# A change to a kernel

A Trainium2 kernel in raw Bass. Each change is traced through the code before it is run; then its result is given, and at the end why.

## The inputs

From the reference program:

~~~python
D_MODEL = 1024
BATCH = 1
SEQ = 128
DEPTH = 1
DEC_BATCH = 1
DEC_SEQ = 512
PAST_LEN = 128
GRID_W = 64
N_BRANCH = 4
BRANCH_WIDTH = D_MODEL // 4
FT_GROUPS = 4
FT_GROUP = BRANCH_WIDTH // FT_GROUPS
RW_HEAD = 64
RW_HEADS = BRANCH_WIDTH // RW_HEAD
RW_LORA_W = 32
RW_LORA_A = 32
RW_LORA_G = 64
RW_GN_EPS = 64e-5
GLA_HEADS = 4
GLA_DV = BRANCH_WIDTH // GLA_HEADS
GLA_DK = GLA_DV // 2
GLA_KEY_WIDTH = GLA_HEADS * GLA_DK
GLA_RANK = 16
GLA_TAU = 16.0
GLA_CHUNK = 64
CONV_W = 3
N_EXPERTS = 64
EXPERT_FF = 256
SHARED_FF = 256
TOP_K = 8
N_GROUPS = 8
TOPK_GROUPS = 4
ROUTED_SCALE = 2.5
MOE_BLOCK = 128
NORM_EPS = 1e-6
IN_SIZES = (BRANCH_WIDTH,
            BRANCH_WIDTH, BRANCH_WIDTH, BRANCH_WIDTH,
            2 * RW_LORA_W, 2 * RW_LORA_A, RW_LORA_G,
            GLA_KEY_WIDTH, GLA_KEY_WIDTH, BRANCH_WIDTH,
            2 * GLA_RANK, BRANCH_WIDTH,
            BRANCH_WIDTH, BRANCH_WIDTH, BRANCH_WIDTH,
            N_BRANCH * D_MODEL)
~~~

The reference program's inputs, by name, type and shape:

~~~text
x_prompt: float32 [1, 128, 1024]
x_sample: float32 [1, 512, 1024]
state_rwkv: float32 [1, 1, 2, 4, 64, 64]
state_gla: float32 [1, 1, 2, 4, 32, 64]
c: float32 [1, 1024]
c_ctx: float32 [1024]
w_mod: float32 [1, 1024, 6144]
b_mod: float32 [1, 6144]
g_norm_mix: float32 [1, 1024]
g_norm_ffn: float32 [1, 1024]
w_in: float32 [1, 1024, 6880]
rw_w0: float32 [1, 2, 256]
rw_w_up: float32 [1, 2, 32, 256]
rw_a0: float32 [1, 2, 256]
rw_a_up: float32 [1, 2, 32, 256]
rw_g_up: float32 [1, 64, 256]
rw_k_k: float32 [1, 256]
rw_k_a: float32 [1, 256]
rw_r_k: float32 [1, 4, 64]
rw_ln_w: float32 [1, 256]
rw_ln_b: float32 [1, 256]
gla_a_up: float32 [1, 2, 16, 128]
gla_a_b: float32 [1, 2, 128]
gla_norm: float32 [1, 256]
conv_w: float32 [1, 3, 256]
w_branch: float32 [1, 4, 256, 1024]
w_out: float32 [1, 1024, 1024]
w_router: float32 [1, 1024, 64]
b_router: float32 [1, 64]
we_gate: float32 [1, 64, 1024, 256]
we_up: float32 [1, 64, 1024, 256]
we_down: float32 [1, 64, 256, 1024]
ws_gate: float32 [1, 1024, 256]
ws_up: float32 [1, 1024, 256]
ws_down: float32 [1, 256, 1024]
g_final: float32 [1024]
~~~

## The kernel

This version passes the check below. Parts that the changes do not touch are left out, as marked.

~~~python
from contextlib import ExitStack
import numpy as np
import concourse.bass as bass
from concourse import mybir
F32, U32, I32 = mybir.dt.float32, mybir.dt.uint32, mybir.dt.int32
ALU = mybir.AluOpType
ACT = mybir.ActivationFunctionType
AX = mybir.AxisListType
P = 128
D = 1024
KD = D // P
T_LAT, T_CTX = 512, 128
T = T_LAT + T_CTX
# ... lines 14 to 23 left out
GA = 64
# ... lines 25 to 28 left out
(IDENT, HEADS, LT, GT, LE, GE, LEV_F, LEV_B) = (0, 1, 2, 3, 4, 5, 6, 13)
(ONES, GBLK, C_END) = (20, 21, 23)
CHUNK = P // 2
NQ = T // CHUNK
(IDENT64, LT64, GT64, LE64, GE64, LEV_F64, LEV_B64, N_MASK) = (0, 1, 2, 3, 4, 5, 11, 17)
class Chain:
    def __init__(self, eng, sem):
        self.eng, self.sem, self.base, self.k = eng, sem, 0, 0
    def link(self, ins):
        ins.then_inc(self.sem, 1)
        self.k += 1
        self.eng.wait_ge(self.sem, self.base + self.k)
    def laps(self, n, per):
        return _Laps(self, n, per)
# ... lines 43 to 62 left out
class Tools:
# ... lines 64 to 76 left out
    def sem(self, name):
        self.used.append(self.nc.alloc_semaphore(f"{self.stage}_{name}"))
        return self.used[-1]
    def sems(self, *names):
        return [self.sem(n) for n in names]
    def ring(self, name, n):
        return [self.sem(f"{name}{i}") for i in range(n)]
def norm_and_project(nc, m):
# ... lines 85 to 87 left out
    with Tools(nc, "norm_and_project") as a:
# ... lines 89 to 116 left out
        with nc.Block() as block:
            @block.sync
            def _(sp):
# ... lines 120 to 127 left out
                sp.dma_start(m.const[:, 0:P], m.constants[:, 0:P]).then_inc(ident_in, 16)
# ... lines 129 to 141 left out
                sp.dma_start(m.const[:, P:], m.constants[:, P:]).then_inc(const_in, 16)
# ... lines 143 to 363 left out
        for lo, hi in ((0, 512), (512, T)):
# ... lines 365 to 367 left out
def project_and_prepare(nc, m, r):
    C0 = -float(np.exp(-0.5))
    KK_AT, ZW, ZA, GATE_AT, BONUS_AT = (10, 0), ((10, 1), (12, 1)), ((11, 0), (13, 0)), (17, 0), (17, 1)
    with Tools(nc, "rwkv_prepare") as a:
# ... lines 372 to 387 left out
        with nc.Block() as block:
# ... lines 389 to 507 left out
            def _(pe):
                def low_rank(d, first):
                    at = first + 32 * d
# ... lines 511 to 555 left out
def rwkv_scan(nc, m, r):
    NL, C = len(LEVELS) - 2, CHUNK
# ... lines 558 to 563 left out
    with Tools(nc, "rwkv_scan") as a:
# ... lines 565 to 573 left out
        Snat, Sout, step = two("Snat", [P, 2, C]), two("Sout", [P, 2, C]), two("step", [P, 2, NQ])
        ps = [a.ps(f"ps_scan{d}", [P, 4, 512]) for d in range(2)]
        sem2 = lambda n: [a.sem(f"{n}_{d}") for d in range(2)]
# ... lines 577 to 593 left out
        with nc.Block() as block:
            @block.sync
            def _(sp):
                sp.dma_start(masks[:].rearrange("p n t -> p (n t)"), m.rwkv_masks).then_inc(masks_in, 16)
# ... lines 598 to 634 left out
            def _(pe):
                ident = lambda par: m.const[rows(par), C * par:C * par + C]
                def tokens(d, ap, q):
# ... lines 638 to 686 left out
                def turn(k):
                    src, dst, lo, hi = turns[k]
# ... lines 689 to 691 left out
                    for q in range(lo, hi):
                        for c in range(2):
                            for par in range(2):
                                at = (q - lo) * 2 * C + c * C
# ... lines 696 to 757 left out
                def turned_states(d, src, done):
                    for c in range(2):
                        for par in range(2):
                            mm = pe.matmul(ps[d][rows(par), 3, c * C:(c + 1) * C], src[d][rows(par), c], ident(par),
# ... lines 762 to 811 left out
            def _(act):
# ... lines 813 to 818 left out
                def copy_turn(k):
                    src, dst, lo, hi = turns[k]
                    d, b = banks_of_turn[k % 4]
                    act.wait_ge(turned, k + 1)
                    act.activation(dst[:, lo:hi, :], ps[d][:, b, 0:(hi - lo) * 2 * C].rearrange(
# ... lines 824 to 871 left out
            def _(dve):
                def gates(d, n):
                    i = min(chunk(d, n), chunk(d, n + 1))
                    return step[d][:, :, i:i + 1].to_broadcast([P, 2, C])
# ... lines 876 to 917 left out
                for d in range(2):
                    dve.tensor_mul(step[d][:, :, 0:NQ - 1], r.mid[d][:, :, 0:NQ - 1], r.mid[d][:, :, 1:NQ]
# ... lines 920 to 941 left out
def rwkv(nc, m):
    spare = lambda lo, n: m.proj[:, lo:lo + n, :].rearrange("p a t -> p (a t)")
# ... lines 944 to 963 left out
def gla_and_merge(nc, m):
# ... lines 965 to 969 left out
    cs = lambda n: m.const[:, n * P:(n + 1) * P]
# ... lines 971 to 978 left out
    with Tools(nc, "gla_and_merge") as a:
# ... lines 980 to 992 left out
        S = [late[:, 4 * T + d * BW:4 * T + (d + 1) * BW] for d in range(2)]
# ... lines 994 to 1009 left out
        w_in, ahead = a.ring("wm_in", 2), a.sem("out_ahead")
# ... lines 1011 to 1020 left out
        with nc.Block() as block:
            @block.sync
            def _(sp):
                for d in range(2):
                    lo = GA + 32 * d
                    sp.dma_start(up[lo:lo + 16, :], m.gla_a_up[0, d]).then_inc(up_in, 16)
                def tile(f):
# ... lines 1028 to 1038 stand in the diff
                        define(at, min(step, to_define - at))
                        at += step
                    if f == 2:
# ... lines 1042 to 1060 left out
                sp.wait_ge(rows_defined, 16 * -(-to_define // step))
# ... lines 1062 to 1091 left out
            def _(pe):
                def half_tile(f, h):
# ... lines 1094 to 1102 left out
                    for k in range(5 * h, 5 * h + 5):
# ... lines 1104 to 1109 left out
                        for lo, hi in ((0, 512), (512, T)):
                            if k < KD:
                                mm = pe.matmul(logit(b)[:, lo:hi], w[:, f % 2, k * P:(k + 1) * P], hT[:, k, lo:hi],
                                               start=(k == 0), stop=(k == KD - 1))
                            else:
                                mm = pe.matmul(drive(b)[:, lo:hi], w[:, f % 2, k * P:(k + 1) * P],
                                               m.branch[:, 2 * n + k - KD, lo:hi], start=(k == KD), stop=(k == KD + 1))
# ... lines 1117 to 1151 left out
                for j in range(2 * NF):
# ... lines 1153 to 1159 left out
                    if j == 2:
                        pe.wait_ge(up_in, 32)
                        pe.wait_ge(y_ready, 3)
                        for d in range(2):
                            at = slice(GA + 32 * d, GA + 32 * d + 16)
                            for lo, hi in ((0, 512), (512, T)):
                                mm = pe.matmul(wide[:, d, lo:hi], up[at, :], pr[at, GDGA, lo:hi], start=True, stop=True)
                        mm.then_inc(up_mm, 1)
                    if j == 3:
                        pe.wait_ge(x_out, 2)
                        for t in range(NT):
                            for c in range(2):
                                mm = pe.transpose(work[:, (2 * t + c) * P:(2 * t + c + 1) * P],
                                                  pr[:, GV + c, t * P:(t + 1) * P], m.const[:, 0:P])
# ... lines 1174 to 1176 left out
                    if j == TURN_AT:
                        pe.wait_ge(prods, 2)
                        pe.wait_ge(copied, NR)
                        for d in range(2):
                            for t in range(NT):
                                mm = pe.transpose(work[:, (NT * d + t) * P:(NT * d + t + 1) * P],
                                                  kd[:, d, t * P:(t + 1) * P], m.const[:, 0:P])
# ... lines 1184 to 1191 left out
            def _(act):
                ch = Chain(act, act_chain)
# ... lines 1194 to 1213 left out
                def turned(to, mm, out):
                    act.wait_ge(mm, 1)
                    for lo in range(0, 2 * T, 512):
                        hi = min(lo + 512, 2 * T)
                        act.activation(to[:, lo:hi], work[:, lo:hi], ACT.Copy).then_inc(out, 1)
# ... lines 1219 to 1254 left out
            def _(dve):
                ch = Chain(dve, dve_chain)
                mask = m.const[:, GBLK * P:(GBLK + 2) * P]
# ... lines 1258 to 1283 left out
                def start(n):
# ... lines 1285 to 1289 left out
                    at = w - 1 if d == 0 else w
                    dve.tensor_sub(diff[n % BUF].rearrange("p (n w) -> p n w", w=2 * w), c,
                                   c[:, :, at:at + 1].to_broadcast([P, T // (2 * w), 2 * w])).then_inc(from_mid, 1)
# ... lines 1293 to 1307 left out
                def copy(n):
# ... lines 1309 to 1313 left out
                    for d in dirs:
                        hold = asks(cs(IDENT if li is None else (LEV_F, LEV_B)[d] + li).bitcast(U32), n)
# ... lines 1316 to 1402 left out
N_EXP, N_GRP, TOP_K, TOP_G, FF = 64, 8, 8, 4, 256
STRIP, PARTS = 32, T // 32
QUADS = N_EXP // 4
MIN_BLOCKS, MAX_BLOCKS, MAX_ROUNDS = T * TOP_K // P, 174, 44
IDX_BLOCKS = MAX_BLOCKS + 2
# ... lines 1408 to 1412 left out
(C_IOTA, C_P, C_TOK, C_REV, C_REV_P, C_LANE, C_LIMIT, C_EVEN, C_TURN, C_J, C_EDGE, C_EDGE_MORE, C_SIZE, C_SIZE_MORE,
 C_TURN_SIZE, C_DONE, C_FIRST, C_FIRST_MORE, C_CAP, C_LAST) = np.cumsum(
# ... lines 1415 to 1417 left out
class Room:
    def __init__(self, *regions):
        self.regions, self.used = regions, [0] * len(regions)
    def take(self, shape, dt=F32):
        n = int(np.prod(shape[1:]))
        at = next(i for i, r in enumerate(self.regions) if self.used[i] + n <= r.shape[1])
        ap = self.regions[at][:, self.used[at]:self.used[at] + n]
        self.used[at] += n
# ... lines 1426 to 1431 left out
def place_experts(m):
# ... lines 1433 to 1436 left out
    part = lambda at, n: free[:, at:at + n]
# ... lines 1438 to 1440 left out
    m.exp_sg, m.exp_hs, m.exp_hsT = (pairs(part(6 * D + 2 * FF * n, 2 * FF)) for n in range(3))
    m.wide = part(6 * D + 6 * FF, 4 * P).rearrange("p (j e) -> p j e", e=N_EXP)
    beyond = flat(m.proj[:])[:, KD * D + NT * D:]
# ... lines 1444 to 1449 stand in the diff
    m.shared_sg, m.shared_hs, m.shared_hsT = part(0, FF), pairs(part(FF, 2 * FF)), pairs(part(3 * FF, 2 * FF))
    m.list_f = part(5 * FF, 4 * P).rearrange("p (g q j) -> p g q j", g=4, q=4)
    m.list_u = part(5 * FF + 4 * P, P).bitcast(U32)
def output_and_route(nc, m):
    with Tools(nc, "output_and_route") as a:
# ... lines 1455 to 1469 left out
        idx_u, idx_g, eq_g = room.take([P, 8], U32), room.take([P, 8]), room.take([P, TOP_G, N_GRP])
# ... lines 1471 to 1474 left out
        addr_u, tok_u = room.take([P, NT, 8], U32), room.take([P, NT], U32)
        no_token = room.take([P, N_EXP * T // P], U32)
# ... lines 1477 to 1497 left out
        ps_gu, ps_y = a.ps("ps_gu", [P, 2 * FF]), a.ps("ps_y", [P, D])
        (w_in, r_in, mix_mm, mix_out, sq_ok, ms_ok, rms_ok, h2_ok, h2_store, turned, h2T_ok, r_mm, r_out, gu_mm, sig_ok,
         hs_ok, hs_turned, hsT_ok, y_mm, y_out, m_ok, pos_mm, pos_ok, zeroed, list_zero, addr_ok, scattered, cnt_mm,
         tab_ok, tab_store, tab_in, e_chain, quarters_ok, move_ok, move_mm, row_ok, row_mm) = a.sems(*(f"e_{n}" for n in (
            "w_in", "r_in", "mix_mm", "mix_out", "sq_ok", "ms_ok", "rms_ok", "h2_ok", "h2_store", "turned", "h2T_ok", "r_mm",
            "r_out", "gu_mm", "sig_ok", "hs_ok", "hs_turned", "hsT_ok", "y_mm", "y_out", "m_ok", "pos_mm", "pos_ok",
            "zeroed", "list_zero", "addr_ok", "scattered", "cnt_mm", "tab_ok", "tab_store", "tab_in", "chain",
# ... lines 1505 to 1507 left out
        given = lambda at, n: rc[:, at:at + n]
        ident, ones, before = (m.const[:, n * P:(n + 1) * P] for n in (IDENT, ONES, LT))
        row = lambda ap, n: ap.unsqueeze(1).to_broadcast([P, n, ap.shape[1]])
        with nc.Block() as block:
            @block.sync
            def _(sp):
# ... lines 1514 to 1524 left out
                for t in range(NT):
                    sp.wait_ge(quarters_ok, t + 1)
# ... lines 1527 to 1537 stand in the diff
                pool.memset(no_token[:], T).then_inc(zeroed, 1)
                pool.wait_ge(zeroed, 1)
                pool.dma_start(m.list_dram.rearrange("(p n) a -> p (n a)", p=P), no_token[:]).then_inc(list_zero, 16)
# ... lines 1541 to 1548 left out
                def scatter(t):
                    pool.wait_ge(addr_ok, t + 1)
                    for j in range(TOP_K):
                        pool.indirect_dma_start(
                            m.list_dram, bass.IndirectOffsetOnAxis(ap=addr_u[:, t, j:j + 1], axis=0),
# ... lines 1554 to 1564 left out
                for g in range(4):
                    pool.indirect_dma_start(m.list_u[:, g * STRIP:(g + 1) * STRIP], None,
                                            m.list_dram.rearrange("(r p) c -> r (p c)", p=STRIP),
                                            bass.IndirectOffsetOnAxis(ap=m.list_row[:, g:g + 1], axis=0)).then_inc(list_in, 16)
            @block.tensor
            def _(pe):
# ... lines 1571 to 1577 left out
                def turn(t):
# ... lines 1579 to 1581 left out
                    for k in range(KD):
                        mm = pe.transpose(ps_t[:, k * P:(k + 1) * P], h2[:, t % 2, k::KD], ident)
# ... lines 1584 to 1591 left out
                def gate_up(t):
                    pe.wait_ge(hs_ok, t)
                    for k in range(KD):
                        mm = pe.matmul(ps_gu[:].rearrange("p (c n) -> p c n", c=2), h2T[t][:, k, :],
# ... lines 1596 to 1603 left out
                def down(t):
                    pe.wait_ge(hs_ok, t + 1)
                    pe.wait_ge(h2T_ok, NT)
                    for k in range(2):
                        mm = pe.transpose(ps_t[:, k * P:(k + 1) * P], hs[:, t % 2, k * P:(k + 1) * P], ident)
# ... lines 1609 to 1643 left out
            def _(act):
# ... lines 1645 to 1658 left out
                def gate(t):
                    act.wait_ge(gu_mm, t + 1)
                    act.wait_ge(hs_ok, t)
                    act.activation(sg[:], ps_gu[:, 0:FF], ACT.Sigmoid).then_inc(sig_ok, 1)
# ... lines 1663 to 1678 left out
            def _(dve):
                ch = Chain(dve, e_chain)
# ... lines 1681 to 1698 left out
                def silu(t):
# ... lines 1700 to 1702 left out
                    ch.link(dve.tensor_mul(hs[:, t % 2, :], sg[:], ps_gu[:, 0:FF]))
                    dve.tensor_mul(hs[:, t % 2, :], hs[:, t % 2, :], ps_gu[:, FF:]).then_inc(hs_ok, 1)
# ... lines 1705 to 1736 left out
                def places(t):
# ... lines 1738 to 1742 left out
                    ch.link(dve.scalar_tensor_tensor(out=addr[:, t, :], in0=idx_e[:, t, :], scalar=float(T),
# ... lines 1744 to 1766 left out
                ch.link(dve.scalar_tensor_tensor(out=key[:], in0=cnt[:], scalar=float(N_EXP), in1=given(C_REV, N_EXP),
                                                 op0=ALU.mult, op1=ALU.add))
                ch.link(dve.tensor_mul(tmp[:], cnt[:], ident[:, 0:N_EXP]))
                ch.link(dve.tensor_reduce(cnt_p[:], tmp[:], AX.X, ALU.add))
                ch.link(dve.scalar_tensor_tensor(out=key_p[:], in0=cnt_p[:], scalar=float(N_EXP), in1=given(C_REV_P, 1),
                                                 op0=ALU.mult, op1=ALU.add))
                ch.link(dve.tensor_scalar(hit[:], key[:], key_p[:], None, ALU.is_gt))
# ... lines 1774 to 1780 left out
                ch.link(dve.tensor_tensor(over[:], by(by_rank[:, 0:1, :], 4, N_EXP),
                                          given(C_LIMIT, 4 * N_EXP).rearrange("p (r e) -> p r e", r=4), ALU.is_gt))
# ... lines 1783 to 1790 left out
                ch.link(dve.scalar_tensor_tensor(out=blocks[:], in0=large[:], scalar=float(ROUND_SMALL), in1=rounds[:],
# ... lines 1792 to 1803 left out
                ch.link(dve.scalar_tensor_tensor(out=inside[:, 0:2], in0=turn[:], scalar=-float(ROUND_LARGE), in1=inside[:, 0:2],
# ... lines 1805 to 1814 left out
                ch.link(dve.scalar_tensor_tensor(out=rank[:], in0=slot[:], scalar=float(QUADS), in1=by(quad[:].unsqueeze(2), 3, 4),
# ... lines 1816 to 1826 left out
                ch.link(dve.scalar_tensor_tensor(out=list_row8[:], in0=by(turn[:].unsqueeze(2), 2, 4), scalar=float(LARGE[0]),
                                                 in1=list_row8[:], op0=ALU.mult, op1=ALU.add))
                ch.link(dve.tensor_scalar(list_row8[:], list_row8[:], 0.0, float(PARTS - 1), ALU.max, ALU.min))
                ch.link(dve.scalar_tensor_tensor(out=list_row8[:], in0=found[:, 0:2, :], scalar=float(PARTS), in1=list_row8[:],
# ... lines 1831 to 1834 left out
                ch.link(dve.scalar_tensor_tensor(out=before_round[:], in0=inside[:, 2:3], scalar=float(ROUND_LARGE),
# ... lines 1836 to 1842 left out
                ch.link(dve.tensor_scalar(c(N_LARGE), c(N_LARGE), float(QUADS), None, ALU.subtract))
                ch.link(dve.tensor_scalar(c(N_SMALL), half[:], -1.0, float(QUADS // 2), ALU.mult, ALU.add))
# ... lines 1845 to 1852 left out
                by_slot = lambda at: given(at, 4 * QUADS).rearrange("p (j g) -> p j g", j=4)
# ... lines 1854 to 1858 left out
                for n, of in enumerate((flat(first), given(C_CAP, N_EXP))):
                    ch.link(dve.tensor_mul(tmp[:], of, hit[:]))
                    ch.link(dve.tensor_reduce(of_expert[:, n:n + 1], tmp[:], AX.X, ALU.add))
                    last = dve.tensor_scalar(diag2[:, n, :], ident[:, 0:N_EXP], of_expert[:, n:n + 1], float(STRIP), ALU.mult,
# ... lines 1863 to 1866 left out
                        ch.link(last)
                silu(2)
                ch.link(dve.tensor_copy(m.iota_e, iota_e))
# ... lines 1870 to 1875 stand in the diff
    RING, ON_PE, LAPS = TOP_K, 5, 2
    room = Room(m.slots)
    rows = room.take([P, LAPS, RING, D])
# ... lines 1879 to 1898 left out
    def on_gpsimd(pool):
        rows_ready(pool)
        for n in range(NT * TOP_K):
# ... lines 1902 to 1906 left out
            pool.indirect_dma_start(rows[:, t % LAPS, j, :], None, m.y_dram,
                                    bass.IndirectOffsetOnAxis(ap=m.y_row[:, t, j:j + 1], axis=0)
# ... lines 1909 to 1927 left out
    def on_vector(dve):
        rows_ready(dve)
        ch = Chain(dve, chain)
        def diagonals(t):
            dve.tensor_mul(diag[:, t % 2], m.const[:, 0:P].unsqueeze(1).to_broadcast([P, ON_PE, P]),
# ... lines 1933 to 1960 left out
def experts(nc, m):
    Q = 4
    with Tools(nc, "experts") as a:
        w_gu, w_dn, idx_all, list_f = m.w_gu, m.w_dn, m.idx_all, m.list_f
# ... lines 1965 to 1970 stand in the diff
        gathered, xT_ok, sig_ok, mul_ok, hs_ok, hs_turned, hsT_ok, y_store = (a.ring(f"b_{n}", 2) for n in (
            "gathered", "xT_ok", "sig_ok", "mul_ok", "hs_ok", "hs_turned", "hsT_ok", "y_store"))
        gu_in, dn_in = a.ring("b_gu_in", SLOTS), a.ring("b_dn_in", SLOTS)
# ... lines 1974 to 1976 left out
        laps = lambda eng: count(eng, N_LAPS, MIN_BLOCKS // 2, MAX_BLOCKS // 2)
        last_lap = lambda eng: count(eng, LAST_LAP, MIN_BLOCKS // 2 - 1, MAX_BLOCKS // 2 - 1)
        ident = m.const[:, 0:P]
        pool_done, list_turn, list_ok = a.sems("b_pool_done", "b_list_turn", "b_list_ok")
        list2_in, list2_ok, list2_turn, y_chain = a.sems("b_list2_in", "b_list2_ok", "b_list2_turn", "b_y_chain")
        pos8, at_row, at_cap, turns3 = m.pos8, *(a.sb(n, [P, NT, TOP_K]) for n in ("at_row", "at_cap", "turns3"))
        HALF2 = IDX_BLOCKS - P
        s_gu_mm, s_sig, s_mul, s_hs_ok, s_turned, s_hsT_ok, s_y_mm, s_y_out = a.sems(
            "s_gu_mm", "s_sig", "s_mul", "s_hs_ok", "s_turned", "s_hsT_ok", "s_y_mm", "s_y_out")
        def entry(eng, row, c, low, top):
            return eng.value_load(m.table[0:1, bass.ds(TAB * row + c, 1)], min_val=low, max_val=top)
# ... lines 1988 to 1992 left out
        sum_sync, sum_gpsimd, sum_tensor, sum_scalar, sum_vector = combine(
            a, m, (ps_y[:], flat(ps_gu[:])), rows_ready)
        with nc.Block() as block:
            @block.sync
            def _(sp):
                total = laps(sp)
                of = lambda ap, e: ap[0][bass.ds(e, 1)]
                def expert(v, s):
                    return entry(sp, v, V_EXPERT + s, 0, N_EXP - 1)
                def done(v, s):
                    return entry(sp, v, V_DONE + s, 1, MAX_BLOCKS)
# ... lines 2004 to 2020 left out
                for b in range(2):
                    sp.sem_inc(hsT_ok[b], 1)
                for c in range(2):
                    sp.sem_inc(y_half_ok[c][1], 1)
# ... lines 2025 to 2045 left out
                for b in range(2):
                    sp.wait_ge(y_store[b], 16 * total)
                sp.sem_inc(all_stored, 1)
                sum_sync(sp)
            @block.gpsimd
            def _(pool):
                pool.memset(m.zero[:], 0.0).then_inc(pool_done, 1)
                n = laps(pool)
                for g in range(Q):
                    pool.indirect_dma_start(m.list_u[:, g * STRIP:(g + 1) * STRIP], None,
                                            m.list_dram.rearrange("(r p) c -> r (p c)", p=STRIP),
                                            bass.IndirectOffsetOnAxis(ap=m.list_row[:, Q + g:Q + g + 1], axis=0)
# ... lines 2058 to 2064 stand in the diff
                                     ).then_inc(pool_done, 1)
                    pool.wait_ge(pool_done, 4 * i + 2 * b + 2)
                    pool.tensor_add(tick[:], m.zero[:], m.zero[:]).then_inc(pool_done, 1)
                    for g in range(Q):
# ... lines 2069 to 2079 stand in the diff
                for b in range(2):
                    gather(b, 0)
# ... lines 2082 to 2098 stand in the diff
            @block.tensor
# ... lines 2100 to 2105 stand in the diff
                    for k in range(KD):
                        mm = pe.matmul(ps_sgu[:], m.merged[:, k, t * P:(t + 1) * P], w_gu[:, SHARED, k // 4, :, k % 4, :],
                                       start=(k == 0), stop=(k == KD - 1))
                    mm.then_inc(s_gu_mm, 1)
                def shared_down(t):
                    pe.wait_ge(s_hs_ok, t - 2)
                    pe.wait_ge(s_hsT_ok, t - 2)
                    for k in range(2):
                        mm = pe.transpose(ps_st[:, k, :], m.shared_hs[:, t % 2, k * P:(k + 1) * P], ident)
# ... lines 2115 to 2126 left out
                shared_down(4)
                pe.wait_ge(list2_ok, 1)
                pe.wait_ge(s_hs_ok, 2)
# ... lines 2130 to 2135 stand in the diff
                    at = at if at in ([0], [0, 2]) else list(range(Q))
                    return [(slots[g], g * STRIP, (at + [Q])[n + 1] * STRIP) for n, g in enumerate(at)]
                def turn_hs(b, lap):
                    pe.wait_ge(hs_ok[b], lap)
                    for k in range(2):
                        mm = pe.transpose(ps_gu[:, b, k * P:(k + 1) * P], hs[:, b, k * P:(k + 1) * P], ident)
                    mm.then_inc(hs_turned[b], 1)
                def down(b, lap, slots, arrivals):
# ... lines 2144 to 2146 left out
                    for c in range(2):
                        pe.wait_ge(y_half_ok[c][1 - b], lap)
                        for k in range(2):
                            for s, lo, hi in tiles(slots):
                                mm = pe.matmul(ps_y[lo:hi, c * 512:(c + 1) * 512], hsT[:, b, k * P + lo:k * P + hi],
                                               w_dn[:, s, k, c * 512:(c + 1) * 512], start=(k == 0), stop=(k == 1))
                        mm.then_inc(y_mm, 1)
                def gate_up(b, lap, slots, arrivals, before):
# ... lines 2155 to 2158 left out
                    for k in range(KD):
                        if before and k == KD - 2:
                            turn_hs(*before[0:2])
                        for s, lo, hi in tiles(slots):
                            mm = pe.matmul(ps_gu[lo:hi, b, :].rearrange("p (c n) -> p c n", c=2), xT[:, b, k, lo:hi],
                                           w_gu[:, s, k // 4, :, k % 4, :], start=(k == 0), stop=(k == KD - 1))
                    mm.then_inc(gu_mm, 1)
                def rounds(sizes, many, lap, v):
# ... lines 2167 to 2169 left out
                    for n in range(per * many):
                        arrivals = 32 * v + 32 * (n // per + 1)
                        slots = of_strip[n % per * Q:(n % per + 1) * Q]
                        at = lap + (n // 2 + 1)
                        gate_up(n % 2, at, slots, arrivals, before)
                        if before:
                            down(*before)
                        before = n % 2, at, slots, arrivals
# ... lines 2178 to 2180 left out
                lap_small, r_small = count(pe, LAP_SMALL, 4, MAX_BLOCKS // 2), count(pe, N_LARGE, 2, MAX_ROUNDS)
# ... lines 2182 to 2187 left out
            def _(act):
                n = laps(act)
                def gate(b, i):
                    act.wait_ge(gu_mm, 2 * i + b + 1)
                    act.activation(sg[:, b, :], ps_gu[:, b, 0:FF], ACT.Sigmoid).then_inc(sig_ok[b], 1)
                def copy_y(b, i):
                    act.wait_ge(y_mm, 4 * i + 2 * b + 2)
                    act.wait_ge(y_store[b], 16 * i)
                    act.activation(y[:, b, 512:D], ps_y[:, 512:D], ACT.Copy).then_inc(y_half_ok[1][b], 1)
                def copy_hs(b, i):
                    act.wait_ge(hs_turned[b], i + 1)
                    act.activation(hsT[:, b, :], ps_gu[:, b, 0:FF], ACT.Copy).then_inc(hsT_ok[b], 1)
# ... lines 2200 to 2210 left out
                def shared_down(t):
                    act.wait_ge(s_turned, t - 1)
                    act.activation(m.shared_hsT[:, t % 2, :], ps_st[:].rearrange("p k t -> p (k t)"), ACT.Copy
# ... lines 2214 to 2232 left out
            def _(dve):
                n = laps(dve)
                dve.wait_ge(list_turn, 1)
# ... lines 2236 to 2241 stand in the diff
                    dve.transpose(xT[:, b].rearrange("p k (g j) -> p k g j", g=Q),
                                  xg[:, b, :].rearrange("p (g k i) -> p k g i", g=Q, k=KD)).then_inc(xT_ok[b], 1)
                def swish(b, i):
                    dve.wait_ge(sig_ok[b], i + 1)
                    dve.wait_ge(hs_turned[b], i)
                    dve.tensor_mul(hs[:, b, :], sg[:, b, :], ps_gu[:, b, 0:FF]).then_inc(mul_ok[b], 1)
                    dve.wait_ge(mul_ok[b], i + 1)
                    dve.tensor_mul(hs[:, b, :], hs[:, b, :], ps_gu[:, b, FF:]).then_inc(hs_ok[b], 1)
                def copy_y(b, i):
                    dve.wait_ge(y_mm, 4 * i + 2 * b + 1)
                    dve.wait_ge(y_store[b], 16 * i)
                    dve.tensor_copy(y[:, b, 0:512], ps_y[:, 0:512]).then_inc(y_half_ok[0][b], 1)
                def lap(i):
                    swish(0, i)
                    copy_y(1, i - 1)
                    turn_x(0, i + 1)
# ... lines 2258 to 2264 stand in the diff
                        [P, TOP_K, N_EXP]), ALU.is_equal))
                    for n, to in enumerate((at_row, at_cap)):
                        ch.link(dve.tensor_mul(m.product, m.wide, row(m.first_cap[:, n, :])))
                        ch.link(dve.tensor_reduce(to[:, t, :], m.product, AX.X, ALU.add))
                def rows_done():
                    ch.link(dve.tensor_add(at_row[:], at_row[:], pos8))
                    ch.link(dve.tensor_tensor(turns3[:], at_cap[:], pos8, ALU.is_le))
                    for r in (2, 3):
                        ch.link(dve.scalar_tensor_tensor(out=m.product[:, 0:NT, 0:TOP_K], in0=at_cap[:], scalar=float(r), in1=pos8,
                                                         op0=ALU.mult, op1=ALU.is_le))
                        ch.link(dve.tensor_add(turns3[:], turns3[:], m.product[:, 0:NT, 0:TOP_K]))
                    ch.link(dve.scalar_tensor_tensor(out=at_cap[:], in0=at_cap[:], scalar=float(ROUND_LARGE * P), in1=turns3[:],
# ... lines 2277 to 2286 left out
                for b in range(2):
                    dve.wait_ge(gathered[b], 16 * Q)
# ... lines 2289 to 2300 stand in the diff
                swish(1, 0)
                copy_y(0, 0)
                rows_of(1)
# ... lines 2304 to 2325 left out
def trunk_kernel(nc, dram):
    m = Stage()
    m.cond, m.lora, m.vectors, m.w_mix = (
        dram["cond"], dram["lora"], dram["vectors"], dram["w_mix"])
    m.w_merge, m.constants, m.route_constants, m.dft_channel = (
        dram["w_merge"], dram["constants"], dram["route_constants"], dram["dft_channel"])
    m.dft_lat, m.dft_ctx, m.x_prompt, m.x_sample = (
        dram["dft_lat"], dram["dft_ctx"], dram["x_prompt"], dram["x_sample"])
    m.state_rwkv, m.state_gla, m.w_mod, m.b_mod = (
        dram["state_rwkv"], dram["state_gla"], dram["w_mod"], dram["b_mod"])
    m.g_norm_mix, m.g_norm_ffn, m.rw_g_up, m.gla_a_up = (
        dram["g_norm_mix"], dram["g_norm_ffn"], dram["rw_g_up"], dram["gla_a_up"])
    m.w_out, m.w_router, m.b_router, m.we_gate = (
        dram["w_out"], dram["w_router"], dram["b_router"], dram["we_gate"])
    m.we_up, m.we_down, m.ws_gate, m.ws_up = (
# ... lines 2341 to 2347 stand in the diff
    m.mod_dram = scratch("mod_dram", [2, 6, D])
    m.hT_dram = scratch("hT_dram", [P, KD, T])
    m.h2_dram = scratch("h2_dram", [T, D])
    m.list_dram = scratch("list_dram", [N_EXP * T, 1], U32)
    m.tab_dram = scratch("tab_dram", [MAX_ROUNDS, TAB], I32)
    m.y_dram = scratch("y_dram", [MAX_BLOCKS * P, D])
    with Tools(nc, "trunk_kernel") as whole:
        m.const = whole.sb("const", [P, C_END * P])
        m.vec = whole.sb("vec", [P, N_VEC])
        m.zero = whole.sb("zero", [P, 1])
        with ExitStack() as branch_life:
# ... lines 2359 to 2373 left out
            m.y_row = whole.sb("y_row", [P, NT, TOP_K], U32)
            m.list_row = whole.sb("list_row", [P, 8], U32)
# ... lines 2376 to 2383 left out
def constants():
    i, j = np.meshgrid(np.arange(P), np.arange(P), indexing="ij")
# ... lines 2386 to 2393 left out
    out = np.concatenate([b.astype(np.float32) for b in blocks], axis=1)
    assert out.shape[1] == C_END * P
    return out
def rwkv_masks():
    i, j = np.meshgrid(np.arange(P) % CHUNK, np.arange(CHUNK), indexing="ij")
    blocks = [i == j, i < j, i > j, i <= j, i >= j]
    for h in LEVELS[:-1]:
        blocks.append((i // (2 * h) == j // (2 * h)) & (i % (2 * h) < h) & (j % (2 * h) >= h))
    for h in LEVELS[:-1]:
        blocks.append((i // (2 * h) == j // (2 * h)) & (i % (2 * h) >= h) & (j % (2 * h) < h))
    out = np.concatenate([b.astype(np.float32) for b in blocks], axis=1)
    assert out.shape[1] == N_MASK * CHUNK
    return out
def fourier_constants():
    k = np.arange(64)
    one = np.exp(-2j * np.pi * np.outer(k, k) / 64)
    ch = np.kron(np.eye(2), one)
    channel = np.concatenate([ch.real, -ch.imag], axis=1)
    grid = np.kron(np.exp(-2j * np.pi * np.outer(np.arange(8), np.arange(8)) / 8), one) / np.sqrt(8 * 64 * 64)
    seq = np.exp(-2j * np.pi * np.outer(np.arange(P), np.arange(P)) / P) / np.sqrt(P * 64)
    lat = np.stack([grid.real, grid.imag], axis=0).reshape(2, 4, P, T_LAT).transpose(2, 1, 0, 3)
    ctx = np.stack([seq.real, seq.imag], axis=1)
    f = lambda v: np.ascontiguousarray(v.astype(np.float32))
    return f(channel), f(lat), f(ctx)
def pack_inputs(v):
    w = v["w_in"][0].reshape(P, KD, -1)
    zeros = lambda n: np.zeros((P, KD, n), np.float32)
    cols = lambda a, n: w[:, :, a:a + n]
    mix = np.concatenate([cols(0, 1152), cols(1152, 64), cols(1728, 16), zeros(16), cols(1744, 16), zeros(16),
                          cols(1216, 512), cols(1760, 1024)], axis=2)
# ... lines 2424 to 2426 left out
    merge = np.concatenate([merge, branch], axis=3).reshape(KD * NB, P, (KD + 2) * P)
    col = lambda a: a.reshape(-1, P).T
    vectors = np.concatenate([col(v[n][0]) for n in (
        "rw_w0", "rw_a0", "rw_k_k", "rw_k_a", "rw_r_k", "rw_ln_w", "rw_ln_b", "gla_a_b", "gla_norm", "conv_w")]
                             + [np.arange(P, dtype=np.float32)[:, None] // 32], axis=1)
    cond = np.stack([v["c_ctx"].reshape(P, KD), v["c"].reshape(P, KD)], axis=2)
# ... lines 2433 to 2439 stand in the diff
    each = lambda v: np.repeat(v, QUADS).tolist()
    large, small = np.array(LARGE), np.array(SMALL)
    ends, starts = (lambda v: np.cumsum(v)[:-1]), (lambda v: np.cumsum(v) - v)
    limits = each(STRIP * small) + sum((each(STRIP * large * r) for r in (1, 2, 3)), [])
    out = np.concatenate([row(*range(N_EXP)), p, p + P * np.arange(NT)[None], row(*range(N_EXP - 1, -1, -1)), N_EXP - 1 - p,
# ... lines 2445 to 2447 left out
                          row(*small[:-1]), row(*(large - small)[:-1]), row(*np.diff(large)),
                          row(*-(-np.cumsum(small) // 4)), row(*each(starts(small))), row(*each(starts(large) - starts(small))),
                          row(*each(large))], axis=1).astype(np.float32)
    assert ((-(-np.cumsum(large) // 4)) == -(-np.cumsum(small) // 4) + 1).all()
# ... lines 2452 to 2458 left out
def kernel(**inputs):
    import concourse.bacc as bacc
    from concourse.bass_utils import run_bass_kernel_spmd
    v = {name: np.asarray(a) for name, a in inputs.items()}
    arrays = {name: np.ascontiguousarray(v[name]) for name in _INS}
# ... lines 2464 to 2468 left out
    dram = {name: nc.dram_tensor(name, a.shape, mybir.dt.from_np(a.dtype), kind="ExternalInput").ap()
            for name, a in arrays.items()}
    for name, shape in _OUTS:
        dram[name] = nc.dram_tensor(name, shape, F32, kind="ExternalOutput").ap()
    trunk_kernel(nc, dram)
    r = run_bass_kernel_spmd(nc, [arrays], core_ids=[0])
    return tuple(r.results[0][name] for name, _ in _OUTS)
~~~

## The check

Each version is built for the chip and then run in the instruction-level simulator with its race detector on. The run must end, and the outputs must be finite and agree with the reference within bounds. A version can fail by a data race, a semaphore race, a deadlock, NaN or inf, wrong values, a read of memory that it has not written, or a refusal by the build. The simulator fills memory that was never written with NaN and refuses most reads of bytes that still belong to an earlier tile.

## Change 1, to the kernel above

~~~diff
--- before.py
+++ after.py
@@ -1028,11 +1028,11 @@
                     n, i = TILES[f]
                     sp.wait_ge(done, f - 1)
                     sp.dma_start(w[:, f % 2, :], m.w_merge[i * NB + n]).then_inc(w_in[f % 2], 16)
-                unused = m.y_dram[MIN_BLOCKS * P:, :].rearrange("(r p) d -> p r d", p=P)
+                unused = m.y_dram.rearrange("(r p) d -> p r d", p=P)
                 def define(r, n):
                     sp.dma_start(unused[:, r:r + n, :], m.const[:, 0:D].unsqueeze(1).to_broadcast([P, n, D])
                                  ).then_inc(rows_defined, 16)
-                to_define, step, at = MAX_BLOCKS - MIN_BLOCKS, 6, 0
+                to_define, step, at = MAX_BLOCKS, 8, 0
                 for f in range(2, NF):
                     tile(f)
                     if f >= 4 and f not in range(DENSE + 5, DENSE + 9) and at < to_define:
@@ -1444,6 +1444,11 @@
     m.idx_all = beyond[:, 0:4 * IDX_BLOCKS].bitcast(U32).rearrange("p (r g) -> p r g", g=4)
     m.pos8 = beyond[:, 4 * IDX_BLOCKS:4 * IDX_BLOCKS + NT * TOP_K].rearrange("p (t j) -> p t j", t=NT)
     extra = m.extra[:]
+    levels = m.const[:, LEV_F * P:ONES * P]
+    m.row_base = levels[:, 512:512 + IDX_BLOCKS]
+    m.no_row = levels[:, 768:768 + IDX_BLOCKS]
+    m.y_idx = levels[:, 1024:1024 + IDX_BLOCKS].bitcast(U32)
+    m.list_c, m.y_at = levels[:, 1280:1280 + P], levels[:, 1500:1502].bitcast(U32)
     m.product = extra[:, 0:TOP_K * N_EXP].rearrange("p (j e) -> p j e", e=N_EXP)
     m.iota_e, m.first_cap = extra[:, 512:512 + N_EXP], extra[:, 576:576 + 2 * N_EXP].rearrange("p (c e) -> p c e", c=2)
     m.idx_e = extra[:, 704:704 + NT * TOP_K].rearrange("p (t j) -> p t j", t=NT)
@@ -1527,11 +1532,12 @@
                     if t >= 1:
                         sp.wait_ge(h2_store, 16 * t)
                     sp.dma_start(m.h2_dram[t * P:(t + 1) * P, :], h2_quarters[:, t % 2, :]).then_inc(h2_store, 16)
+                sp.dma_start(m.row_base, m.row_base_in).then_inc(tab_in, 16)
                 sp.wait_ge(tab_ok, 1)
                 sp.dma_start(m.tab_dram, tab[0:MAX_ROUNDS, :]).then_inc(tab_store, 16)
                 sp.wait_ge(tab_store, 16)
                 sp.dma_start(m.table[:], m.tab_dram.rearrange("b c -> (b c)").unsqueeze(0)).then_inc(tab_in, 16)
-                sp.wait_ge(tab_in, 16)
+                sp.wait_ge(tab_in, 32)
                 sp.wait_ge(h2_store, 16 * NT)
             @block.gpsimd
             def _(pool):
@@ -1870,6 +1876,7 @@
                 dve.wait_ge(row_mm, 1)
                 ch.link(dve.tensor_copy(m.first_cap, ps_r[:, 256:256 + 2 * N_EXP].rearrange("p (c e) -> p c e", c=2)))
                 dve.wait_ge(list_in, 64)
+                ch.link(dve.tensor_copy(m.list_c, m.list_u))
                 ch.link(dve.tensor_copy(m.list_f, m.list_u.rearrange("p (g j) -> p g j", g=4).unsqueeze(2).to_broadcast(
                     [P, 4, 4, P // 4])))
 def combine(a, m, ps, rows_ready):
@@ -1965,6 +1972,7 @@
         xg, xT, y, sg, hs, hsT = m.exp_xg, m.exp_xT, m.exp_y, m.exp_sg, m.exp_hs, m.exp_hsT
         idx = a.sb("idx_b", [P, 2, Q], U32)
         tick = a.sb("tick", [P, 1])
+        y_at, at_done = m.y_at, a.sem("b_at_done")
         ps_sgu, ps_st, ps_sy = a.ps("ps_shared_gu", [P, 2, FF]), a.ps("ps_shared_t", [P, 2, P]), a.ps("ps_shared_y", [P, D])
         ps_gu = a.ps("ps_gu_b", [P, 2, 2 * FF])
         ps_y = a.ps("ps_y_b", [P, D])
@@ -2058,7 +2066,6 @@
                                             ).then_inc(list2_in, 16)
                 pool.wait_ge(list_ok, 1)
                 quarters = m.h2_dram.rearrange("t (q c) -> (t q) c", q=Q)
-                y_blocks = m.y_dram.rearrange("(r p) d -> r p d", p=P)
                 def gather(b, i):
                     pool.wait_ge(pool_done, 4 * i + 2 * b + 1)
                     pool.tensor_copy(idx[:, b, :], idx_all[:, bass.ds(2 * i + b, 1), :].rearrange("p a g -> p (a g)")
@@ -2069,11 +2076,15 @@
                         pool.indirect_dma_start(xg[:, b, g * D // Q:(g + 1) * D // Q], None, quarters,
                                                 bass.IndirectOffsetOnAxis(ap=idx[:, b, g:g + 1], axis=0),
                                                 bounds_check=Q * T - 1, oob_is_err=False).then_inc(gathered[b], 16)
-                def store(b, i, made):
+                pool.sem_inc(at_done, 8)
+                def store(b, i, made, lap2):
                     for c in range(2):
                         pool.wait_ge(y_half_ok[c][b], made + b)
-                    pool.dma_start(y_blocks[bass.ds(2 * i + b, 1)].rearrange("a p d -> p (a d)"), y[:, b, :]
-                                   ).then_inc(y_store[b], 16)
+                    pool.tensor_copy(y_at[:, b:b + 1], m.y_idx[:, bass.ds(2 * i + b, 1)]).then_inc(at_done, 1)
+                    pool.wait_ge(at_done, 4 * lap2 + 2 * b + 1)
+                    pool.tensor_add(tick[:], m.zero[:], m.zero[:]).then_inc(at_done, 1)
+                    pool.indirect_dma_start(m.y_dram, bass.IndirectOffsetOnAxis(ap=y_at[:, b:b + 1], axis=0), y[:, b, :], None,
+                                            bounds_check=MAX_BLOCKS * P - 1, oob_is_err=False).then_inc(y_store[b], 16)
                 def ahead(b, i):
                     pool.wait_ge(xT_ok[b], i + 1)
                     gather(b, i + 1)
@@ -2082,17 +2093,17 @@
                 for b in range(2):
                     ahead(b, 0)
                 ahead(0, 1)
-                store(0, 0, 1)
+                store(0, 0, 1, 2)
                 ahead(1, 1)
                 with pool.Fori(2, n) as i:
-                    store(1, i - 2, i - 1)
+                    store(1, i - 2, i - 1, i)
                     ahead(0, i)
-                    store(0, i - 1, i)
+                    store(0, i - 1, i, i + 1)
                     ahead(1, i)
                 n1 = last_lap(pool)
-                store(1, n1 - 1, n1)
-                store(0, n1, n)
-                store(1, n1, n)
+                store(1, n1 - 1, n1, n)
+                store(0, n1, n, n + 1)
+                store(1, n1, n, n + 1)
                 sum_gpsimd(pool)
                 for b in range(2):
                     pool.wait_ge(gathered[b], 16 * Q * n + 16 * Q)
@@ -2100,6 +2111,7 @@
             def _(pe):
                 for g in range(Q):
                     mm = pe.transpose(ps_gu[:, 0, g * P:(g + 1) * P], list_f[:, g].rearrange("p q j -> p (q j)"), ident)
+                mm = pe.transpose(ps_gu[:, 1, 0:P], m.list_c, ident)
                 mm.then_inc(list_turn, 1)
                 def shared_gate_up(t):
                     pe.wait_ge(s_hs_ok, t - 3)
@@ -2130,6 +2142,7 @@
                 for g in range(Q):
                     mm = pe.transpose(ps_sgu[:, g // 2, g % 2 * P:(g % 2 + 1) * P], list_f[:, g].rearrange("p q j -> p (q j)"),
                                       ident)
+                mm = pe.transpose(ps_st[:, 0, :], m.list_c, ident)
                 mm.then_inc(list2_turn, 1)
                 def tiles(slots):
                     at = [0] + [g for g in range(1, Q) if slots[g] != slots[g - 1]]
@@ -2236,6 +2249,11 @@
                 dve.tensor_scalar(idx_all[:, 0:P, :].rearrange("p r g -> p g r"),
                                   ps_gu[:, 0, :].rearrange("p (g r) -> p g r", g=Q),
                                   float(Q), m.vec[:, QUAD:QUAD + 1], ALU.mult, ALU.add).then_inc(list_ok, 1)
+                ch = Chain(dve, y_chain)
+                def stored_rows(lo, hi, tokens):
+                    ch.link(dve.tensor_scalar(m.no_row[:, lo:hi], tokens, float(T - 1), float(MAX_BLOCKS * P), ALU.is_gt, ALU.mult))
+                    ch.link(dve.tensor_add(m.y_idx[:, lo:hi], m.no_row[:, lo:hi], m.row_base[:, lo:hi]))
+                stored_rows(0, P, ps_gu[:, 1, 0:P])
                 def turn_x(b, i):
                     dve.wait_ge(gathered[b], 16 * Q * i + 16 * Q)
                     dve.wait_ge(gu_mm, 2 * i + b - 1)
@@ -2258,7 +2276,6 @@
                     swish(1, i)
                     copy_y(0, i)
                     turn_x(1, i + 1)
-                ch = Chain(dve, y_chain)
                 row = lambda ap: ap.unsqueeze(1).to_broadcast([P, TOP_K, N_EXP])
                 def rows_of(t):
                     ch.link(dve.tensor_tensor(m.wide, row(m.iota_e), m.idx_e[:, t, :].unsqueeze(2).to_broadcast(
@@ -2289,12 +2306,14 @@
                     dve.transpose(xT[:, b].rearrange("p k (g j) -> p k g j", g=Q),
                                   xg[:, b, :].rearrange("p (g k i) -> p k g i", g=Q, k=KD)).then_inc(xT_ok[b], 1)
                 dve.wait_ge(list2_in, 64)
+                ch.link(dve.tensor_copy(m.list_c, m.list_u))
                 dve.tensor_copy(m.list_f, m.list_u.rearrange("p (g j) -> p g j", g=4).unsqueeze(2).to_broadcast(
                     [P, 4, 4, P // 4])).then_inc(list2_ok, 1)
                 dve.wait_ge(list2_turn, 1)
                 ch.link(dve.tensor_scalar(idx_all[:, P:IDX_BLOCKS, :].rearrange("p r g -> p g r"),
                                           ps_sgu[:].rearrange("p a (b r) -> p (a b) r", b=2)[:, :, 0:HALF2],
                                           float(Q), m.vec[:, QUAD:QUAD + 1], ALU.mult, ALU.add))
+                stored_rows(P, IDX_BLOCKS, ps_st[:, 0, 0:HALF2])
                 swish(0, 0)
                 rows_of(0)
                 turn_x(0, 1)
@@ -2341,7 +2360,7 @@
         dram["we_up"], dram["we_down"], dram["ws_gate"], dram["ws_up"])
     m.ws_down, m.g_final, m.y_prompt, m.y_sample = (
         dram["ws_down"], dram["g_final"], dram["y_prompt"], dram["y_sample"])
-    m.rwkv_masks = dram["rwkv_masks"]
+    m.rwkv_masks, m.row_base_in = dram["rwkv_masks"], dram["row_base"]
     m.new_rwkv, m.new_gla = (
         dram["new_rwkv"], dram["new_gla"])
     scratch = lambda name, shape, dt=F32: nc.dram_tensor(name, shape, dt, kind="Internal").ap()
@@ -2433,7 +2452,8 @@
     lora = np.concatenate([v["rw_w_up"][0].reshape(64, BW), v["rw_a_up"][0].reshape(64, BW)], axis=0)
     c = np.ascontiguousarray
     return {"w_mix": c(mix), "w_merge": c(merge), "vectors": c(vectors), "cond": c(cond), "lora": c(lora),
-            "rwkv_masks": rwkv_masks()}
+            "rwkv_masks": rwkv_masks(),
+            "row_base": c((np.arange(P)[:, None] + P * np.arange(IDX_BLOCKS)[None]).astype(np.float32))}
 def route_constants():
     p = np.arange(P)[:, None]
     row = lambda *v: np.broadcast_to(np.array(v), (P, len(v)))
~~~

### Trace

1. The hunks in order.
 - `unused` becomes all of `y_dram`; `to_define, step` go from 134, 6 to 174, 8 (`rows_defined`).
 - `levels = m.const[:, LEV_F * P:ONES * P]` now holds `row_base`, `no_row`, `y_idx`, `list_c`, `y_at`.
 - `sp` loads `row_base` on `tab_in`; the wait goes from 16 to 32.
 - Vector copies `list_u` to `list_c` at the end of the routing stage.
 - `experts` gets semaphore `at_done`; `y_blocks` goes.
 - `store` becomes a `y_at` copy, a wait, a `tick` add and an indirect scatter; its callers get `lap2`.
 - PE transposes `list_c` into `ps_gu[:, 1, 0:P]`, later into `ps_st[:, 0, :]`.
 - Vector computes `y_idx` in `stored_rows`; `ch` is made earlier.
 - `list_c` is copied again after `list2_in`.
 - Host input `row_base`.

2. Row definition. MIN_BLOCKS is 640*8/128 = 40, so the old loop made ceil(134/6) = 23 calls. The new one makes ceil(174/8) = 22: at = 0, 8, ..., 168, the last with min(8, 6) = 6 blocks, ending at 174. The reshape of `w_merge` to KD*NB indicates 32 tiles; f = 4..31 less four excluded is 24 chances, enough for 22. The wait is 16*22 = 352, exactly what is issued. The source `m.const[:, 0:D]` is columns 0 to 1023 and is not altered in this stage.

3. Layout of `levels`: columns 768 to 2560, width 14*128 = 1792. `row_base` 512..688, `no_row` 768..944, `y_idx` 1024..1200, `list_c` 1280..1408, `y_at` 1500..1502. No two overlap and all fit. Does something still read the level masks? Their printed readers are `copy(n)` and, for columns 768 to 1023, `define`, both in `gla_and_merge`, an earlier stage; the routing stage names IDENT, ONES and LT, and the later stages `m.const[:, 0:P]`. Lines 1455 to 1469, where the routing room is formed, are left out; no printed line places anything else in these columns.

4. `tab_in`. The `row_base` DMA adds 16 and the table DMA adds 16. Could a wait be met by a mix of partial counts? The only printed wait is now 32, the whole total, so both have landed. The Trainium skill's page on DMA says intermediate values of a shared semaphore prove nothing; none is used here. `row_base` is therefore in SBUF before the stage ends.

5. `list_c` lifetime. The first copy follows `wait_ge(list_in, 64)` and is linked. In `experts`, PE's fifth transpose reads it and that instruction carries `list_turn`. Vector waits `list_turn` 1 long before its second copy, so the overwrite follows the read. The TensorE page of the Trainium skill has matmuls completing in program order, so moving the increment to the fifth transpose still covers the four before it. The second copy is linked, then the `list_f` copy increments `list2_ok`, which PE awaits before transposing again. Both writes precede their reads.

6. PSUM. `ps_gu` is [P, 2, 512] float32, so index 1 is a second bank. Can PE overwrite bank 1 while vector reads tokens? `gate_up(1)` consumes `xT[:, 1]`, which vector writes in its `transpose`, after `stored_rows(0, P, ...)` with both operations linked. The wait itself is in left-out lines 2155 to 2158, but the xT dependency existed already. PE work in bank 0 is another bank, so no collision arises.

7. `ps_st`. Its earlier users are `shared_down(t)` transposes and the ScalarE copy to `shared_hsT`. Is the copy for t = 4 finished before `list_c` lands there? The PE body of `shared_down(4)` must multiply by `shared_hsT`, which that copy produces; its wait lies in left-out lines 2115 to 2126. After that no printed line writes `ps_st`. Vector reads 0:HALF2 = 48 columns after `list2_turn`, whose carrier is the new transpose.

8. Values. `list_u` holds block r on partition r, and column g*32+j holds the token of strip g. Transposed, partition g*32+j, column r. xT's columns are `(g j)`, so y's partition is also g*32+j: they match. Empty entries are T = 640, and 640 > 639 gives 1*22272. `row_base` is p + 128r, so empty rows become at least 22272, above the bound 174*128-1 = 22271, and are skipped. Real rows get 128r + p, the row that the dense store used. The largest sum is 22272 + 22527 = 44799, exact in fp32 before conversion to U32. Tokens come from PSUM as the only PSUM input; the add has two SBUF inputs starting at partition 0.

9. `at_done` by hand. `sem_inc` gives 8. `store(0, 0, 1, 2)`: copy to 9, wait 4*2+0+1 = 9, tick to 10. i = 2: `store(1, 0, 1, 2)` copy 11, wait 11, tick 12; `store(0, 1, 2, 3)` copy 13, wait 13, tick 14. Last trip i = n-1: `store(0, n-2, n-1, n)` waits 4n+1. Then `store(1, n1-1, n1, n)` waits 4n+3, and the final two wait 4n+5 and 4n+7. Each target is the full total so far, so no other increment can stand in, and none is unreachable.

10. Is `y_at[:, b]` overwritten while the previous scatter still reads it? `store(b, i)` first waits `y_half_ok[c][b]` at `made + b`. For b = 0, i = 1 that is 2, requiring `copy_y(0, 1)`, which waited `y_store[0]` ≥ 16. That is the previous scatter's full count. For b = 1 the offset is the extra increment from `sp`. A middle trip, i = 5: `store(1, 3, 4, 5)` waits 5 = 1 + four copies, the fourth having awaited 48, three scatters. Closed by the full DMA count.

11. First read of `y_idx` by pool: `store(0, 0, ...)` needs `y_half_ok[0][0]` ≥ 1, given by vector's `copy_y(0, 0)`, printed after both linked `stored_rows` calls. Both ranges are written by then. The scatter's own read of `y_at` follows the wait on the copy's increment.

12. `tick` is now written by `gather` and `store` on one engine under two semaphores. Are those writes unordered? Between them stands a copy issued after the earlier tick and awaited before the later one, on a FIFO queue; the GPSIMD page of the Trainium skill gives each core its own 16 partitions, so the same bytes are written by the same core in order. `m.zero` is only read.

13. The end: `sp` waits `y_store[b]` at 16*total for both b, then `all_stored`, before combination. Skipped rows are never gathered for a token, and all of `y_dram` has been defined. Scatters in flight write different rows. `row_base` enters through `pack_inputs`, [128, 176], as `rwkv_masks` does.

14. Forecast: nothing found fails. The riskiest new access is the scatter's read of `y_at`, closed by `pool.wait_ge(at_done, 4 * lap2 + 2 * b + 1)` and by the `y_store` wait in `copy_y`. The remaining doubt is hidden use of the `levels` columns and the shared `tick`.

Verdict before the run: it passes the check (chance of passing: 80 in 100).

### Result

The version passed the check. It also gave the right result on a Trainium2 chip.

## Why change 1 passed

A near version failed with a data race:

~~~text
RaceCondition: Single-core race (core 0)
WRITE(const_49) without proper synchronization with prior op READ(const_49) that updates experts_b_y_store0 to 16, but this WRITE only waited on experts_b_y_store0 >= 0 since its last clear or decrement (17 increments before that are not counted).
Prior Instruction I-8671 :  PL DMACopy out=[dt.float32@y_dram_set:[[1024, 22272], [1, 1024]]] in=[dt.float32@proj_set:[[14080, 128], [1, 1024]], dt.uint32@const_49_set+2268:[[2944, 128], [1, 1]], R[Pool_val_22271_8669]] queue=qPoolDynamic mode=Copy oob_is_err=False cce_op=AluOpType.bypass single_packet=False ant_dge_precooked=False  update:S[experts_b_y_store0]+=16
[cut]
~~~

From that version to this one (the hunks that bear on the fault; 2 others are left out):

~~~diff
--- before.py
+++ after.py
@@ -2077,9 +2077,10 @@
                                                 bass.IndirectOffsetOnAxis(ap=idx[:, b, g:g + 1], axis=0),
                                                 bounds_check=Q * T - 1, oob_is_err=False).then_inc(gathered[b], 16)
-                def store(b, i, made):
-                    pool.tensor_copy(y_at[:, b:b + 1], m.y_idx[:, bass.ds(2 * i + b, 1)]).then_inc(at_done, 1)
-                    pool.wait_ge(at_done, 4 * i + 2 * b + 1)
+                pool.sem_inc(at_done, 8)
+                def store(b, i, made, lap2):
                     for c in range(2):
                         pool.wait_ge(y_half_ok[c][b], made + b)
+                    pool.tensor_copy(y_at[:, b:b + 1], m.y_idx[:, bass.ds(2 * i + b, 1)]).then_inc(at_done, 1)
+                    pool.wait_ge(at_done, 4 * lap2 + 2 * b + 1)
                     pool.tensor_add(tick[:], m.zero[:], m.zero[:]).then_inc(at_done, 1)
                     pool.indirect_dma_start(m.y_dram, bass.IndirectOffsetOnAxis(ap=y_at[:, b:b + 1], axis=0), y[:, b, :], None,
~~~

The place most likely to break is the reuse of `y_at[:, b:b + 1]`: the indirect scatter reads its row indices from SBUF, and the next `store` of the same b overwrites them. In this version the `y_half_ok` waits stand before the copy. For b = 0, i = 1, `pool.wait_ge(y_half_ok[c][b], made + b)` asks for 2. That value comes from `copy_y(0, 1)`, which first awaited `y_store[0]` at 16, the full count of the earlier scatter. So the index read has ended before the copy writes.

The near version put `pool.tensor_copy(y_at...)` ahead of those waits. Its message names the pair: a DMA reading the uint32 const column, updating `experts_b_y_store0` to 16, and a WRITE of const that had waited on that semaphore only at >= 0. The offset 2268 is 768 + 1500, which is `y_at[:, 0:1]`. The part of the message shown does not print the second instruction, but that `tensor_copy` is the only printed line in `experts` that writes this column. The two versions also differ in the `at_done` targets and in two hunks that are left out; the message does not point at the `at_done` targets.

The rule comes from the message and from the DMA page: a DMA's accesses are known to be finished at its completion semaphore's full count, and here that count reaches Pool through `y_half_ok`. The chip run of this version was right; no chip run of the near version is shown.

The trace in hindsight. The forecast was right. Step 10 decided it: it asks whether `y_at` is overwritten under a scatter in flight and closes it with `y_half_ok` at 2, behind `y_store[0]` at 16. Recounted, its middle trip holds: b = 1, i = 5 waits 5, the fourth copy having awaited 48. Step 9's targets hold: 9, 11, 13, then 4n+1, 4n+3, 4n+5, 4n+7. Step 2's 22 calls and 352 hold, and step 8's 44799. Steps 3, 6 and 7 rested on left-out lines (the routing room, `gate_up`'s wait, PE's body of `shared_down`), and step 2 inferred 32 tiles; the pass settles the hidden use of the `levels` columns for the check. The pass and the chip run also settle the `tick` doubt for this version.

To carry over. When a plain store becomes an indirect one, its SBUF index column becomes a DMA source: check that each rewrite of that column comes after a wait that implies the earlier DMA's full completion count, and that this wait stands before the write.
